# A change to a kernel

A Trainium2 kernel in Tile. Each change is traced through the code before it is run; then its result is given, and at the end why.

## The inputs

From the reference program:

~~~python
D_MODEL = 2048
BATCH = 1
SEQ = 256
DEPTH = 1
DEEPNORM_ALPHA = (2.0 * DEPTH) ** 0.25
DEEPNORM_BETA = (8.0 * DEPTH) ** -0.25
LN_EPS = 1e-5
RMS_EPS = 1e-6
ROPE_THETA = 10000.0
NEG_INF = -1e30
Q_BLOCK = 128
D_FF = 5632
FFN_RES_WEIGHT = 0.5
MLA_HEADS = 8
MLA_Q_RANK = 512
MLA_KV_RANK = 256
MLA_NOPE_DIM = 128
MLA_ROPE_DIM = 64
MLA_V_DIM = 128
NSA_HEADS = 8
NSA_KV_HEADS = 2
NSA_HEAD_DIM = 128
NSA_GROUP = NSA_HEADS // NSA_KV_HEADS
CMP_BLOCK = 32
CMP_STRIDE = 16
CMP_HIDDEN = 256
SEL_BLOCK = 64
SEL_TOPK = 16
WINDOW = 512
N_BRANCH = 3
FORCE_BONUS = 1e4
MIX_WIDTH = MLA_HEADS * MLA_V_DIM + NSA_HEADS * NSA_HEAD_DIM
NSA_KV_WIDTH = NSA_KV_HEADS * NSA_HEAD_DIM
IN_SIZES = (MLA_Q_RANK, MLA_KV_RANK, MLA_ROPE_DIM, NSA_HEADS * NSA_HEAD_DIM,
            NSA_KV_WIDTH, NSA_KV_WIDTH, NSA_KV_WIDTH, NSA_KV_WIDTH, NSA_KV_WIDTH, NSA_KV_WIDTH,
            N_BRANCH * NSA_HEADS)
IN_COLS = sum(IN_SIZES)
kernel_name = "hybrid_mla_nsa_macaron_deepnorm"
~~~

The reference program's inputs, by name, type and shape:

~~~text
x: float32 [1, 256, 2048]
ffn1_w_gate: float32 [1, 2048, 5632]
ffn1_w_up: float32 [1, 2048, 5632]
ffn1_w_down: float32 [1, 5632, 2048]
ln1_g: float32 [1, 2048]
ln1_b: float32 [1, 2048]
w_in: float32 [1, 2048, 3416]
mla_q_norm_g: float32 [1, 512]
mla_w_uq: float32 [1, 512, 1536]
mla_kv_norm_g: float32 [1, 256]
mla_w_ukv: float32 [1, 256, 2048]
nsa_gate_b: float32 [1, 24]
nsa_cmp_pe_k: float32 [1, 32, 128]
nsa_cmp_w1_k: float32 [1, 4096, 256]
nsa_cmp_w2_k: float32 [1, 256, 128]
nsa_cmp_pe_v: float32 [1, 32, 128]
nsa_cmp_w1_v: float32 [1, 4096, 256]
nsa_cmp_w2_v: float32 [1, 256, 128]
w_out: float32 [1, 2048, 2048]
ln2_g: float32 [1, 2048]
ln2_b: float32 [1, 2048]
ffn2_w_gate: float32 [1, 2048, 5632]
ffn2_w_up: float32 [1, 2048, 5632]
ffn2_w_down: float32 [1, 5632, 2048]
ln3_g: float32 [1, 2048]
ln3_b: float32 [1, 2048]
~~~

## The kernel

This version passes the check below. Parts that the changes do not touch are left out, as marked.

~~~python
import math
from contextlib import ExitStack
import numpy as np
import concourse.bass as bass
import concourse.tile as tile
from concourse import mybir
from concourse._compat import with_exitstack
from concourse.masks import make_identity
F32 = mybir.dt.float32
F32R = mybir.dt.float32r
AF = mybir.ActivationFunctionType
OP = mybir.AluOpType
AX = mybir.AxisListType
PSUM = bass.MemoryType.PSUM
P = 128
D = 2048
S = 256
NT = S // P
FF = 5632
KD = D // P
NCH = 512
ALPHA = 2.0 ** 0.25
LN_EPS = 1e-5
RMS_EPS = 1e-6
NEG = -1e30
HD = 128
QR, KVR, RD = 512, 256, 64
NCMP = 15
CB, CS = 32, 16
O_CKV, O_KR, O_Q, O_KC, O_KS, O_KW, O_G = 512, 768, 832, 1856, 2368, 2880, 3392
KT = 2
HEAD, SPARE = 8, 2
NM = 8
NW = 9
GATE, GATE7 = (0, 1, 2, 3, 4, 5, 6, 7), (2, 4, 5)
UP, UP7 = (0, 1, 3, 2, 4, 6, 5, 7), (1, 2, 4, 5)
LATE = (0, 3, 1, 6, 2, 4, 5, 7)
DOWN, DOWN7 = (4, 0, 1, 5, 2, 3, 6, 7), (0, 1, 2, 3)
FIRST = ("kn", "km", "lm", "ln")
DFF, DLAST, DTR, DEV, DLN, DSM = 4, 2, 7, 2, 4, 4
@with_exitstack
def layer(ctx: ExitStack, tc: tile.TileContext, a: dict, out: bass.AP):
    nc = tc.nc
    PE, V, A, G = nc.tensor, nc.vector, nc.scalar, nc.gpsimd
    const = ctx.enter_context(tc.tile_pool(name="const", bufs=1))
    rawp = ctx.enter_context(tc.tile_pool(name="rawp", bufs=5))
    sump = ctx.enter_context(tc.tile_pool(name="sump", bufs=3))
    hip = ctx.enter_context(tc.tile_pool(name="hip", bufs=6))
    lop = ctx.enter_context(tc.tile_pool(name="lop", bufs=6))
    tp = ctx.enter_context(tc.tile_pool(name="tp", bufs=16))
    work = ctx.enter_context(tc.tile_pool(name="work", bufs=2))
    att = ctx.enter_context(tc.tile_pool(name="att", bufs=1))
    stat = ctx.enter_context(tc.tile_pool(name="stat", bufs=3))
    bank = ctx.enter_context(tc.tile_pool(name="bank", bufs=8, space=PSUM))
    f = lambda t: t.bitcast(F32)
    W = {n: (a.get(n), (k // P) // KT, w) for n, (k, w) in _CHUNKS.items()}
    W2 = {n: (a[n + "_2"], (FF if "down" in n else D) // P // KT) for n in _PAIRED}
    def am(dt=F32):
        return att.tile([P, 8, P], dt, name="m", bufs=NM)
    def am2(dt=F32):
        m = am(dt)
        return m[:, 0:4, :], m[:, 4:8, :]
    def wk(shape):
        w = work.tile([P, NCH], F32, name="w", bufs=NW)
        if len(shape) == 3:
            return w[:, :shape[1] * shape[2]].rearrange("p (a b) -> p a b", a=shape[1])
        return w
    def bcast(src, n):
        return bass.AP(tensor=src.tensor, offset=src.offset, ap=[[0, P], [1, n]])
    def split(hi, lo, src):
        A.copy(hi, src)
        V.tensor_tensor(lo, src, f(hi), op=OP.subtract)
    def mm3(ps, x, wh, wl, first, last):
        xh, xl = x
        PE.matmul(ps, xh, wh, start=first, stop=False)
        PE.matmul(ps, xh, wl, start=False, stop=False)
        PE.matmul(ps, xl, wh, start=False, stop=last)
    lanes, now, flags, held = {}, [0], {}, [False]
    def until(*names):
        while any(n not in flags or flags[n] > now[0] for n in names):
            yield 1
    def flag(*name):
        flags[name] = now[0] + DEV
    def spawn(gen, lane=None):
        lanes.setdefault(lane if lane is not None else object(), []).append([now[0], gen])
    def steps():
        for q in list(lanes):
            while lanes[q] and lanes[q][0][0] <= now[0]:
                d = next(lanes[q][0][1], None)
                if d is not None:
                    lanes[q][0][0] = now[0] + d
                else:
                    lanes[q].pop(0)
                    if lanes[q]:
                        lanes[q][0][0] = now[0]
            if not lanes[q]:
                del lanes[q]
    def tick(n):
        for _ in range(n):
            now[0] += 1
            steps()
    def drain(*which):
        while any(q in lanes for q in which) if which else lanes:
            tick(1)
    turn = [0]
    def new_raw():
        turn[0] += 1
        return (sump if turn[0] % 8 >= 5 else rawp).tile([P, KT, NCH], F32, name="sum" if turn[0] % 8 >= 5 else "raw")
    ahead = {}
    def load(w, c, pc, spare=False):
        if (id(w), c, pc[0]) in ahead:
            return ahead.pop((id(w), c, pc[0]))
        ap, pairs, n = w[:3]
        paired = len(w) > 3
        k0, kn = pc[0], len(pc)
        assert pc == list(range(k0, k0 + kn)) and k0 // KT == pc[-1] // KT
        r0 = (c * pairs + k0 // KT) * P
        raw = new_raw()
        order = list(range(kn))
        if paired:
            r0 = (c // 2 * pairs + k0 // KT) * P
            src = w[3][r0:r0 + P].rearrange("p (i j n) -> p i j n", i=2, j=2)[:, :, c % 2, :]
            if c % 2:
                order = order[::-1]
            if kn < KT:
                at = k0 % KT if c % 2 == 0 else 1 - k0 % KT
                src = src[:, at:at + 1]
            nc.sync.dma_start(raw[:, :kn, :n], src)
        else:
            nc.sync.dma_start(raw[:, :kn, :n], ap[r0:r0 + P].rearrange("p (k n) -> p k n", k=KT)[:, k0 % KT:k0 % KT + kn])
        if spare:
            out = []
            for j in range(kn):
                hi, lo = (m.rearrange("p a b -> p (a b)")[:, :n] for m in am2(F32R))
                split(hi, lo, raw[:, j, :n])
                out.append((hi, lo))
            return [out[j] for j in order]
        hi = hip.tile([P, KT, NCH], F32R, name="whi")
        lo = lop.tile([P, KT, NCH], F32R, name="wlo")
        split(hi[:, :kn, :n], lo[:, :kn, :n], raw[:, :kn, :n])
        return [(hi[:, j, :n], lo[:, j, :n]) for j in order]
    def new_bank():
        return bank.tile([P, NCH], F32, name="bank")
    def gemm(x, w, c, ks, finish, head=0, tail=0, spare=0, first=KT, each=None, nxt=None):
        n = w[2]
        ps = [new_bank()[:, :n] for _ in range(NT)]
        pcs, i = [], 0
        while i < len(ks):
            step = first if i < KT else KT
            pcs.append(ks[i:i + step])
            i += step
        def go(t, pc, wp):
            for k, (hi, lo) in zip(pc, wp):
                mm3(ps[t], x(k, t), hi, lo, k == ks[0], k == ks[-1])
        mid = [pcs[i:i + 1] for i in range(head, len(pcs) - tail)]
        at = 0
        for r in ([pcs[:head]] if head else []) + mid + ([pcs[len(pcs) - tail:]] if tail else []):
            end = r[-1] is pcs[-1]
            held = []
            for pc in r:
                held.append((pc, load(w, c, pc, at == 0 and len(held) < spare)))
                go(0, *held[-1])
                if len(r) > 1:
                    tick(1)
            if end:
                if nxt:
                    ahead[id(nxt[0]), nxt[1], nxt[2]] = load(nxt[0], nxt[1], [nxt[2] + j for j in range(KT)])
                finish(0, ps[0])
            for h in held:
                go(1, *h)
                if len(r) > 1:
                    tick(1)
            if end:
                finish(1, ps[1])
            if len(r) == 1:
                tick(2)
            if each:
                each(at)
            at += 1
    def gemm2(x, xs, kps, seven, w, cp, finish, each=None, head=0, pre=None):
        src, pairs = W2[w]
        B, todo = {}, []
        s_at = [n for n, i in enumerate(kps) if i in seven]
        for i in kps:
            k, l = 2 * i, 2 * i + 1
            if i in seven:
                todo.append((i, [("p1", (k, 0), "kn"), ((0, 1), 3, "lm"), ((0, 0), (l, 0), "ln"), ("p5", 0, "t1"),
                                 ("p7", 2, "t3"), ("p6", 1, "t2"), ((1, 0), (l, 1), "t4")]))
            else:
                ops = {"kn": (k, 0), "lm": (l, 1), "ln": (l, 0), "km": (k, 1)}
                todo.append((i, [((t, ops[name][1]), (ops[name][0], t), name)
                                 for name in (FIRST if pre and not todo else ops) for t in range(NT)]))
        first, last = {}, {}
        for i, ops in todo:
            for o, op in enumerate(ops):
                first.setdefault(op[0], (i, o))
                last[op[0]] = (i, o)
        rest, heads = {}, []
        def weights(at, i):
            rows = src[(cp * pairs + i) * P:(cp * pairs + i + 1) * P]
            new = (lambda: rawp.tile([P, KT, NCH], F32, name="raw")) if seven else new_raw
            a_, b_ = new(), new()
            wt = {}
            def new_parts():
                if head and at == 0:
                    return [am(F32R).rearrange("p (k a) b -> p k (a b)", k=KT) for _ in range(2)]
                return hip.tile([P, KT, NCH], F32R, name="whi"), lop.tile([P, KT, NCH], F32R, name="wlo")
            def parts(v, names):
                n = len(names)
                hi, lw = new_parts()
                split(hi[:, :n], lw[:, :n], v[:, :n])
                for j in range(n):
                    wt[names[j]] = (hi[:, j], lw[:, j])
# ... lines 214 to 229 left out
            if i in seven:
                t13, t24 = (sump.tile([P, KT, NCH], F32, name="sum") for _ in range(2))
# ... lines 232 to 238 left out
        def mul(i, o, b, xp, name, wt):
            if b not in B:
                B[b] = new_bank()
            xp = sl(xs[i], xp) if isinstance(xp, int) else x(*xp)
            mm3(B[b], xp, *wt[name], first[b] == (i, o), last[b] == (i, o))
        for at, (i, ops) in enumerate(todo):
# ... lines 245 to 247 left out
            if at < head:
# ... lines 249 to 253 left out
                heads.append((i, ops, wt))
                if at == head - 1:
                    for i, ops, wt in heads:
                        for o, (b, xp, name) in enumerate(ops):
# ... lines 258 to 262 left out
            for o, (b, xp, name) in enumerate(ops):
                mul(i, o, b, xp, name, wt)
                if o == 3:
                    tick(1)
            if s_at and at == s_at[-1]:
                p1, q, u, z = (wk([P, NCH]) for _ in range(4))
                A.copy(p1, B["p1"])
                V.tensor_tensor(q, B["p6"], p1, op=OP.add)
                V.tensor_tensor(u, B["p7"], q, op=OP.add)
                V.tensor_tensor(q, B["p5"], q, op=OP.subtract)
                V.tensor_tensor(z, B["p5"], u, op=OP.subtract)
                rest = {(0, 0): p1, (0, 1): q, (1, 0): u, (1, 1): z}
            held[0] = bool(s_at) and s_at[0] - 1 <= at <= s_at[-1]
            tick(1)
            if each:
                each(at)
        for b in [(t, j) for t in range(NT) for j in range(2)]:
            if rest:
                V.tensor_tensor(rest[b], B[b], rest[b], op=OP.add)
            finish(*b, rest.get(b, B[b]))
    def new_T():
        return (tp.tile([P, 4, P], F32R, name="thi"), tp.tile([P, 4, P], F32R, name="tlo"))
    def sl(pair, j):
        return pair[0][:, j, :], pair[1][:, j, :]
    ident = const.tile([P, P], F32, name="ident")
    make_identity(nc, ident)
    y = [const.tile([P, D], F32, name=f"y{t}") for t in range(NT)]
    xT = {(kc, t): None for kc in range(4) for t in range(NT)}
    def sums(v):
        x11, x12, x21, x22 = v
        s = wk([P, 4, P])
        V.tensor_tensor(s[:, 0], x21, x22, op=OP.subtract)
        V.tensor_tensor(s[:, 1], s[:, 0], x11, op=OP.subtract)
        V.tensor_tensor(s[:, 2], x11, x21, op=OP.subtract)
        V.tensor_tensor(s[:, 3], s[:, 1], x12, op=OP.add)
        return s
    def parts(s):
        hl = am2(F32R)
        split(*hl, s)
        return hl
    xs0 = {}
    def load_x(k, n=2):
        raw = new_raw()[:, 0, :].rearrange("p (k n) -> p k n", k=KT)
        nc.sync.dma_start(raw[:, :n, :], a["xT"][k // KT * P:(k // KT + 1) * P, k % KT * S:(k % KT + n) * S]
                          .rearrange("p (k n) -> p k n", n=S))
        for t in range(NT):
            if k % 4 == 0:
                xT[k // 4, t] = new_T()
            hi, lo = xT[k // 4, t]
            j = k % 4
            split(hi[:, j:j + n, :], lo[:, j:j + n, :], raw[:, :n, t * P:(t + 1) * P])
        if k // KT in UP7:
            xs0[k // KT] = parts(sums([raw[:, j, t * P:(t + 1) * P] for t in range(NT) for j in range(2)]))
    def load_consts():
        c = {}
        kept = sum(w for n, w in _PACK if n[:2] != "w2")
        pack = const.tile([P, kept], F32, name="pack")
        nc.sync.dma_start(pack, a["pack"][:, :kept])
        at = 0
# ... lines 322 to 326 left out
        c["gate_b"] = const.tile([P, 24], F32, name="gate_b")
        G.dma_start(c["gate_b"], bcast(a["nsa_gate_b"], 24))
        z = const.tile([P, S], F32, name="cmask")
# ... lines 330 to 333 left out
        one = const.tile([P, NT, NCMP], F32, name="vmask")
        G.memset(one, 1.0)
        zero = const.tile([P, NT, NCMP], F32, name="nmask")
# ... lines 337 to 341 left out
        mh = const.tile([P, 1], F32, name="mhalf")
        G.memset(mh, -0.5)
        c["mhalf"] = mh
        return c
    def ffn(name, x, xs, done, begin=None, after=None, late=()):
        wg, wu, wd = (W[name + n] + (W2[name + n][0],) for n in ("_w_gate", "_w_up", "_w_down"))
        groups = [[0, 1, 2, 3], [4, 5, 6, 7], [8, 9, 10]]
        late = list(late)
        hT, hS, hs, sg = {}, {}, {}, {}
        def trans(cs, ready, want=()):
            for c in cs:
                v, sums_too = [], c in want
# ... lines 354 to 371 left out
        def gate(c0):
            def fin(t, j, r):
                A.activation(r, r, AF.Silu)
                sg[c0 + j, t] = r
            if c0:
                gemm2(x, xs, GATE, GATE7, name + "_w_gate", c0 // 2, fin)
                return
            def first(t, j, ps):
                sg[j, t] = wk([P, NCH])
                A.activation(sg[j, t], ps, AF.Silu)
            def rest(at):
                if begin and at == 7:
                    cst.update(load_consts())
# ... lines 385 to 388 left out
        def up(c0):
            def fin(t, j, r):
                hs[c0 + j, t] = sg[c0 + j, t]
                V.tensor_tensor(hs[c0 + j, t], r, sg[c0 + j, t], op=OP.mult)
            gemm2(x, xs, LATE if c0 in (4, 8) else UP, UP7, name + "_w_up", c0 // 2, fin, each=after if c0 == 0 else None)
            spawn(trans((c0, c0 + 1), now[0] + DFF, (0, 1, 4, 5, 9)), "T")
        def last():
            def fin(t, j, r):
                if j == 0:
                    A.activation(r, r, AF.Silu)
# ... lines 399 to 402 left out
            spawn(trans((10,), now[0] + DLAST), "T")
        def down(gi):
            grp = groups[gi]
            ks = list(range(grp[0] * 4, (grp[-1] + 1) * 4))
            xh = lambda k, t: sl(hT[k // 4, t], k % 4)
            def fin(t, n, ps):
                yc = y[t][:, n * NCH:(n + 1) * NCH]
                if gi == 0:
# ... lines 411 to 430 left out
    def rstd_of(v, eps):
        r = stat.tile([P, 1], F32, name="rstd")
        V.tensor_scalar(r, v, eps, None, op0=OP.add)
        G.tensor_tensor(r, r, cst["mhalf"], op=OP.pow)
        return r
    def ln_stats(t, n):
        if n == 0:
            st[t] = stat.tile([P, 4, 6], F32, name=f"bn{t}", bufs=1)
        V.bn_stats(st[t][:, n, :], y[t][:, n * NCH:(n + 1) * NCH])
    def norm_T(src, gcol, bcol, dst, k0):
        pt = new_bank().rearrange("p (a b) -> p a b", a=4)
        nj = src.shape[1] // P
        for j in range(nj):
            PE.transpose(pt[:, j, :], src[:, j * P:(j + 1) * P], ident)
        v = wk([P, 4, P])
        for j in range(nj):
            k = k0 + j
            if bcol is None:
                V.tensor_scalar(v[:, j, :], pt[:, j, :], gcol[:, k:k + 1], None, op0=OP.mult)
            elif j % 2:
                A.activation(v[:, j, :], pt[:, j, :], AF.Identity, bias=bcol[:, k:k + 1], scale=gcol[:, k:k + 1])
            else:
                V.tensor_scalar(v[:, j, :], pt[:, j, :], gcol[:, k:k + 1], bcol[:, k:k + 1], op0=OP.mult, op1=OP.add)
        split(dst[0][:, :nj, :], dst[1][:, :nj, :], v[:, :nj, :])
        return v
    def ln_rows(t, eps):
        mv = stat.tile([P, 2], F32, name="mv")
        V.bn_aggr(mv, st[t].rearrange("p a b -> p (a b)"))
        return mv[:, 0:1], rstd_of(mv[:, 1:2], eps)
    def ln(t, name, eps, x, xs=None):
        yc = [y[t][:, n * NCH:(n + 1) * NCH] for n in range(4)]
        with tc.high_priority():
            mu, r = ln_rows(t, eps)
            mr = stat.tile([P, 1], F32, name="mr")
            V.scalar_tensor_tensor(mr, mu, -1.0, r, op0=OP.mult, op1=OP.mult)
            for n in range(4):
                if n % 2 == 0:
                    V.tensor_scalar(yc[n], yc[n], mu, r, op0=OP.subtract, op1=OP.mult)
                else:
                    A.activation(yc[n], yc[n], AF.Identity, bias=mr, scale=r)
        yield DLN
        for n in range(4):
            x[n, t] = new_T()
            v = norm_T(yc[n], cst[name + "_g"], cst[name + "_b"], x[n, t], 4 * n)
            for j in range(2):
                if xs is not None and 2 * n + j in UP7:
                    xs.setdefault(2 * n + j, []).extend(v[:, 2 * j + i, :] for i in range(2))
            yield 1
    def ln_res(name, n):
        g, b = wk([P, NCH]), wk([P, NCH])
        G.dma_start(g, bcast(a[name + "_g"][0, n * NCH:(n + 1) * NCH], NCH))
        G.dma_start(b, bcast(a[name + "_b"][0, n * NCH:(n + 1) * NCH], NCH))
        for t in range(NT):
            yc = y[t][:, n * NCH:(n + 1) * NCH]
            V.tensor_tensor(yc, yc, g, op=OP.mult)
            V.tensor_tensor(yc, yc, b, op=OP.add)
    def ln_out(t, eps, gb):
        mu, r = ln_rows(t, eps)
        for n in range(4):
            cs = slice(n * NCH, (n + 1) * NCH)
            yc = y[t][:, cs]
            V.scalar_tensor_tensor(yc, yc, mu, gb[n][0], op0=OP.subtract, op1=OP.mult)
            V.scalar_tensor_tensor(yc, yc, r, gb[n][1], op0=OP.mult, op1=OP.add)
            nc.sync.dma_start(out[t * P:(t + 1) * P, cs], yc)
    cst = {}
    def begin(i):
        load_x(max(1, 2 * i), 2 if i else 1)
    def load_y(i):
        t, n = i // 4, i % 4
        nc.sync.dma_start(y[t][:, n * NCH:(n + 1) * NCH], a["x"][t * P:(t + 1) * P, n * NCH:(n + 1) * NCH])
    w0, ps0 = wk([P, NCH]), new_bank()
    V.memset(w0, 0.0)
    for _ in range(2):
        PE.matmul(ps0, w0[:, :P], w0, start=True, stop=True)
    load_x(0, 1)
    x1 = {}
    def done1(t, n):
        ln_stats(t, n)
        if n == 3:
            spawn(ln(t, "ln1", 4 * LN_EPS, x1))
            steps()
    ffn("ffn1", lambda k, t: sl(xT[k // 4, t], k % 4), xs0, done1, begin=begin, after=load_y)
    w_in = W["w_in"]
    xin = lambda k, t: sl(x1[k // 4, t], k % 4)
    KALL = list(range(KD))
    def rope(dst, ps, cos, sin, h, d):
        hf = d // 2
        u = wk([P, 4, HD])
        uv = u.rearrange("p a b -> p (a b)")[:, :h * d].rearrange("p (h d) -> p h d", h=h)
        cb = cos[:, None, :].broadcast_to([P, h, d])
        sb = sin[:, None, :].broadcast_to([P, h, d])
        V.tensor_tensor(dst, ps, cb, op=OP.mult)
        V.tensor_tensor(uv[:, :, :hf], ps[:, :, hf:], sb[:, :, :hf], op=OP.mult)
        V.tensor_tensor(uv[:, :, hf:], ps[:, :, :hf], sb[:, :, hf:], op=OP.mult)
        V.tensor_tensor(dst, dst, uv, op=OP.add)
    def rms(ps, n):
        junk = wk([P, NCH])
        ss = stat.tile([P, 1], F32, name="ss")
        A.activation(junk[:, :n], ps, AF.Square, accum_out=ss)
        v = stat.tile([P, 1], F32, name="ms")
        V.tensor_scalar(v, ss, 1.0 / n, None, op0=OP.mult)
        r = rstd_of(v, RMS_EPS)
        o = wk([P, NCH])
        V.tensor_scalar(o[:, :n], ps, r, None, op0=OP.mult)
        return o[:, :n]
    cq, ckv = {}, {}
    krT = att.tile([P, 2, NT, P], F32, name="krT")
    gates = att.tile([P, NT, 24], F32, name="gates")
    def fin_a(t, ps):
        def go():
            o = rms(ps, QR)
            yield DTR
            cq[t] = new_T()
            norm_T(o, cst["mla_q_norm_g"], None, cq[t], 0)
        spawn(go())
        steps()
    def fin_b(t, ps):
        def go():
            o = rms(ps[:, :KVR], KVR)
            kr = wk([P, 2, P])
            V.memset(kr, 0.0)
            rope(kr[:, 0:1, :RD], ps[:, KVR:KVR + RD].rearrange("p (h d) -> p h d", h=1), cst["cos64"][:, t, :],
                 cst["sin64"][:, t, :], 1, RD)
            V.tensor_copy(kr[:, 1, RD:], kr[:, 0, :RD])
            z = stat.tile([P, 24], F32, name="gz")
            V.tensor_tensor(z, ps[:, KVR + RD:KVR + RD + 24], cst["gate_b"], op=OP.add)
            A.activation(z, z, AF.Exp, scale=-1.0)
            V.tensor_scalar(z, z, 1.0, None, op0=OP.add)
            V.reciprocal(gates[:, t, :], z)
            yield DTR
            ckv[t] = new_T()
            norm_T(o, cst["mla_kv_norm_g"], None, ckv[t], 0)
            pt = new_bank().rearrange("p (a b) -> p a b", a=4)
            for j in range(2):
                PE.transpose(pt[:, j, :], kr[:, j, :], ident)
            A.copy(krT[:, :, t, :], pt[:, 0:2, :])
        spawn(go())
        steps()
    uq, ukv = W["mla_w_uq"], W["mla_w_ukv"]
    gemm(xin, w_in, 0, KALL, fin_a, head=HEAD, spare=SPARE, nxt=(W["w_in_b"], 0, 0))
    gemm(xin, W["w_in_b"], 0, KALL, fin_b, nxt=(w_in, 3, 0))
    def flat(t, h):
        return t.rearrange("p a b -> p (a b)").rearrange("p (h s) -> p h s", h=h)
    kcT, vcT = (flat(m, 2) for m in am2())
    def fin_c(t, ps):
        def go():
            kt = wk([P, 4, HD])
            pv = ps.rearrange("p (h d) -> p h d", h=4)
            rope(kt[:, 0:2, :], pv[:, 0:2, :], cst["cos128"][:, t, :], cst["sin128"][:, t, :], 2, HD)
            A.copy(kt[:, 2:4, :], pv[:, 2:4, :])
            yield DTR
            pt = new_bank().rearrange("p (a b) -> p a b", a=4)
            for j in range(4):
                PE.transpose(pt[:, j, :], kt[:, j, :], ident)
            A.copy(kcT[:, :, t * P:(t + 1) * P], pt[:, 0:2, :])
            A.copy(vcT[:, :, t * P:(t + 1) * P], pt[:, 2:4, :])
            flag("c", t)
        spawn(go())
        steps()
    gemm(xin, w_in, 3, KALL, fin_c, nxt=(uq, 2, 0))
    mix = {}
    def softmax(s, K, valid, gate, nh):
        mx = stat.tile([P, 4], F32, name="mx")
        V.tensor_reduce(mx[:, :nh], s, axis=AX.X, op=OP.max, negate=True)
        sm = stat.tile([P, 4], F32, name="sm")
        for h in range(nh):
            if valid is None:
                A.activation(s[:, h, :], s[:, h, :], AF.Exp, bias=mx[:, h:h + 1], accum_out=sm[:, h:h + 1])
            else:
                A.activation(s[:, h, :], s[:, h, :], AF.Exp, bias=mx[:, h:h + 1])
        if valid is not None:
            V.tensor_tensor(s, s, valid[:, None, :].broadcast_to([P, nh, K]), op=OP.mult)
            V.tensor_reduce(sm[:, :nh], s, axis=AX.X, op=OP.add)
        rs = stat.tile([P, 4], F32, name="rs")
        V.tensor_scalar(rs[:, :nh], sm[:, :nh], 1e-30, None, op0=OP.max)
        V.reciprocal(rs[:, :nh], rs[:, :nh])
        if gate is not None:
            V.tensor_tensor(rs[:, :nh], rs[:, :nh], gate, op=OP.mult)
        if K > P:
            for h in range(nh):
                A.mul(s[:, h, :], s[:, h, :], rs[:, h:h + 1])
        else:
            V.tensor_tensor(s, s, rs[:, :nh, None].broadcast_to([P, nh, K]), op=OP.mult)
    def causal(ps, t, nh, scale, gate):
        K = (t + 1) * P
# ... lines 616 to 624 left out
        for b in range(t + 1):
            for h in range(nh):
                PE.transpose(pv[:, b, h, :], sv[:, h, b * P:(b + 1) * P], ident)
        pT = wk([P, NCH])
        A.copy(pT[:, :nh * K], pt[:, :nh * K])
        yield DEV
        return pT[:, :nh * K].rearrange("p (b h q) -> p b h q", b=t + 1, h=nh)
    MSC = float((HD + RD) ** -0.5)
    NSC = float(HD ** -0.5)
    qrT = []
    def fin_qr(t, ps):
        def go():
            qt = wk([P, NCH])
            qv = qt.rearrange("p (h d) -> p h d", d=RD)
            rope(qv, ps.rearrange("p (h d) -> p h d", d=RD), cst["cos64"][:, t, :], cst["sin64"][:, t, :], 8, RD)
            yield DTR
            pt = new_bank().rearrange("p (a b) -> p a b", a=4)
            for j in range(4):
                PE.transpose(pt[:, j, :], qt[:, j * P:(j + 1) * P], ident)
            A.copy(qrT[t], pt)
            flag("mr", t)
        spawn(go(), f"mlar{t}")
        steps()
    def mla_proj(g, nxt):
        qnT, knT, vm = (am2() for _ in range(3))
        knT = [k.rearrange("p (h t) q -> p h t q", h=2) for k in knT]
        def fin_q(t, ps):
            def go():
                qt = wk([P, 4, HD])
                A.copy(qt, ps.rearrange("p (h d) -> p h d", h=4))
                yield DTR
                pt = new_bank().rearrange("p (a b) -> p a b", a=4)
                for j in range(4):
                    PE.transpose(pt[:, j, :], qt[:, j, :], ident)
                A.copy(qnT[t], pt)
                flag("mq", g, t)
            spawn(go(), f"mla{g}q{t}")
            steps()
        def fin_kv(hp):
            def fin(t, ps):
                def go():
                    pv = ps.rearrange("p (h d) -> p h d", h=2)
                    kt = wk([P, 2, HD])
                    A.copy(kt, pv[:, :, 0:HD])
                    A.copy(vm[t][:, 2 * hp:2 * hp + 2, :], pv[:, :, HD:])
                    yield DTR
                    pt = new_bank().rearrange("p (a b) -> p a b", a=4)
                    for j in range(2):
                        PE.transpose(pt[:, j, :], kt[:, j, :], ident)
                    A.copy(knT[hp][:, :, t, :], pt[:, 0:2, :])
                    flag("mk", g, hp, t)
                spawn(go(), f"mla{g}k{hp}{t}")
                steps()
            return fin
        gemm(lambda k, t: sl(cq[t], k), uq, g, list(range(4)), fin_q, nxt=(ukv, 2 * g, 0))
        for hp in range(2):
            gemm(lambda k, t: sl(ckv[t], k), ukv, 2 * g + hp, list(range(2)), fin_kv(hp),
                 nxt=nxt if hp else (ukv, 2 * g + 1, 0))
        return g, qnT, knT, vm
    def mla_att(g, qnT, knT, vm):
        def unit(t, h0, nh):
            K = (t + 1) * P
            yield from until(("mr", t), ("mq", g, t))
            for hp in range(h0 // 2, (h0 + nh) // 2):
                yield from until(*[("mk", g, hp, b) for b in range(t + 1)])
            ps = new_bank()
            for h in range(nh):
                hh = h0 + h
                o = ps[:, h * K:(h + 1) * K]
                PE.matmul(o, qnT[t][:, hh, :], knT[hh // 2][:, hh % 2].rearrange("p t q -> p (t q)")[:, :K], start=True,
                          stop=False)
                PE.matmul(o, qrT[t][:, 2 * g + hh // 2, :], krT[:, hh % 2].rearrange("p t q -> p (t q)")[:, :K],
                          start=False, stop=True)
            pT = yield from causal(ps[:, :nh * K], t, nh, MSC, None)
            po = new_bank().rearrange("p (a b) -> p a b", a=4)
            for h in range(nh):
                for b in range(t + 1):
                    PE.matmul(po[:, h, :], vm[b][:, h0 + h, :], pT[:, b, h, :], start=b == 0, stop=b == t)
            if (g, t) not in mix:
                mix[g, t] = new_T()
            split(mix[g, t][0][:, h0:h0 + nh, :], mix[g, t][1][:, h0:h0 + nh, :], po[:, :nh, :])
        for i, (t, h0, nh) in enumerate(((1, 0, 2), (1, 2, 2), (0, 0, 4))):
            spawn(unit(t, h0, nh), "AB"[i % 2])
    kT, vv = {}, {}
    def new_kv(n):
        k, v = am2()
        kT[n] = flat(k, 2)
        vv[n] = [v[:, 2 * t:2 * t + 2, :] for t in range(NT)]
    def fin_kv2(n):
        def fin(t, ps):
            def go():
                pv = ps.rearrange("p (h d) -> p h d", h=4)
                kt = wk([P, 4, HD])
                rope(kt[:, 0:2, :], pv[:, 0:2, :], cst["cos128"][:, t, :], cst["sin128"][:, t, :], 2, HD)
                A.copy(vv[n][t], pv[:, 2:4, :])
                yield DTR
                pt = new_bank().rearrange("p (a b) -> p a b", a=4)
                for j in range(2):
                    PE.transpose(pt[:, j, :], kt[:, j, :], ident)
                A.copy(kT[n][:, :, t * P:(t + 1) * P], pt[:, 0:2, :])
                flag(n, t)
            spawn(go(), f"kv{n}{t}")
            steps()
        return fin
    qTs = {}
    def q_proj(g, nxt):
        def fin(t, ps):
            def go():
                qt = wk([P, 4, HD])
                rope(qt, ps.rearrange("p (h d) -> p h d", h=4), cst["cos128"][:, t, :], cst["sin128"][:, t, :], 4, HD)
                yield DTR
                pt = new_bank().rearrange("p (a b) -> p a b", a=4)
                for j in range(4):
                    PE.transpose(pt[:, j, :], qt[:, j, :], ident)
                if t == 0:
                    qTs[g, 0], qTs[g, 1] = am2()
                A.copy(qTs[g, t], pt)
                flag("q", g, t)
            spawn(go(), f"q{g}{t}")
            steps()
        gemm(xin, w_in, 1 + g, KALL, fin, nxt=nxt)
    kcmpT = att.tile([P, 2, 16], F32, name="kcmpT")
    vcmp = att.tile([16, 2, HD], F32, name="vcmp")
    def compress(src, n):
        yield from until(("c", 0), ("c", 1))
        blk = [wk([P, NCH]).rearrange("p (l h i) -> p l h i", l=CS, h=2) for _ in range(2)]
        sv = src.rearrange("p h (i l) -> p l h i", l=CS)
        for o in range(2):
            pe = cst["pe_" + n][:, o * CS:(o + 1) * CS]
            V.memset(blk[o][:, :, :, NCMP:], 0.0)
            for h in range(2):
                V.tensor_tensor(blk[o][:, :, h, :NCMP], sv[:, :, h, o:o + NCMP],
                                pe[:, :, None].broadcast_to([P, CS, NCMP]), op=OP.add)
        yield 2
        pa = new_bank()
        w1 = a["nsa_cmp_w1_" + n]
        for l0 in range(0, CB, 4):
            raw = rawp.tile([P, KT, NCH], F32, name="raw")
            rv = raw.rearrange("p k n -> p (k n)").rearrange("p (l n) -> p l n", l=4)
            nc.sync.dma_start(rv, w1[l0 // 4 * P:(l0 // 4 + 1) * P].rearrange("p (l n) -> p l n", l=4))
            for j in range(4):
                l = l0 + j
                PE.matmul(pa[32 * j:32 * j + 32, :256], blk[l // CS][:, l % CS].rearrange("p h i -> p (h i)"),
                          rv[:, j, :], start=l0 == 0, stop=l0 + 4 == CB, tile_position=(0, 32 * j))
            yield 2
        hs, w2 = wk([P, NCH]), wk([P, 2, P])
        nc.sync.dma_start(w2.rearrange("p m d -> p (m d)"), cst["w2_" + n])
        A.copy(hs[:, :256], pa[:, :256])
        yield 4
        pt = new_bank().rearrange("p (a b) -> p a b", a=4)
        for m in range(2):
            PE.transpose(pt[:, m, :], hs[:, m * P:(m + 1) * P], ident)
        hid = att.tile([P, 2, 32], F32, name="hid", bufs=1)
        x = stat.tile([P, 2, 32], F32, name="gx", bufs=2)
        u = stat.tile([P, 2, 32], F32, name="gu", bufs=2)
        V.tensor_reduce(x, pt[:, 0:2, :].rearrange("p m (j c) -> p m c j", j=4), axis=AX.X, op=OP.add)
        V.tensor_tensor(u, x, x, op=OP.mult)
        V.tensor_tensor(u, u, x, op=OP.mult)
        V.scalar_tensor_tensor(u, u, 0.044715, x, op0=OP.mult, op1=OP.add)
        A.activation(u, u, AF.Tanh, scale=math.sqrt(2.0 / math.pi))
        V.tensor_scalar(u, u, 1.0, 0.5, op0=OP.add, op1=OP.mult)
        V.tensor_tensor(hid, u, x, op=OP.mult)
        yield 4
        po = new_bank().rearrange("p (a b) -> p a b", a=4)
        if n == "k":
            for m in range(2):
                PE.matmul(po[:, 0, :32], w2[:, m, :], hid[:, m, :], start=m == 0, stop=m == 1)
            V.tensor_copy(kcmpT.rearrange("p h i -> p (h i)"), po[:, 0, :32])
            flag("kcmp")
        else:
            for h in range(2):
                for m in range(2):
                    PE.matmul(po[:16, h, :], hid[:, m, h * 16:(h + 1) * 16], w2[:, m, :], start=m == 0, stop=m == 1)
            V.tensor_copy(vcmp, po[:16, 0:2, :])
            flag("vcmp")
    def nsa_att(g):
        pcTs = {}
        def cmp(t):
            yield from until(("q", g, t), ("kcmp",))
            qT = qTs[g, t]
            ps = new_bank().rearrange("p (a b) -> p a b", a=4)
            for h in range(4):
                PE.matmul(ps[:, h, :NCMP], qT[:, h, :], kcmpT[:, g, :NCMP], start=True, stop=True)
            pc = work.tile([P, 4, NCMP], F32, name="pc")
            V.scalar_tensor_tensor(pc, ps[:, :, :NCMP], NSC,
                                   cst["neg"][:, t, :][:, None, :].broadcast_to([P, 4, NCMP]), op0=OP.mult, op1=OP.add)
            softmax(pc, NCMP, cst["valid"][:, t, :], gates[:, t, 4 * g:4 * g + 4], 4)
            yield DSM
            pt = new_bank().rearrange("p (a b) -> p a b", a=4)
            for h in range(4):
                PE.transpose(pt[:NCMP, h, :], pc[:, h, :], ident)
            pcTs[t] = wk([P, 4, P])[:NCMP]
            V.tensor_copy(pcTs[t], pt[:NCMP])
            flag("pc", g, t)
        def unit(t, h0, nh):
            K = (t + 1) * P
            yield from until(("q", g, t), *[("sel", b) for b in range(t + 1)])
            qT = qTs[g, t]
            for bi, n in ((1, "sel"), (2, "win")):
                yield from until(*[(n, b) for b in range(t + 1)])
                ps = new_bank()
                for h in range(nh):
                    PE.matmul(ps[:, h * K:(h + 1) * K], qT[:, h0 + h, :], kT[n][:, g, :K], start=True, stop=True)
                gc = gates[:, t, bi * 8 + 4 * g + h0:bi * 8 + 4 * g + h0 + nh]
                pT = yield from causal(ps[:, :nh * K], t, nh, NSC, gc)
                if bi == 1:
                    yield from until(("pc", g, t), ("vcmp",))
                    po = new_bank().rearrange("p (a b) -> p a b", a=4)
                    pov = po[:, :nh, :].rearrange("p h q -> p (h q)")
                    PE.matmul(pov, vcmp[:NCMP, g, :], pcTs[t][:, h0:h0 + nh, :].rearrange("p h q -> p (h q)"), start=True,
                              stop=False)
                for b in range(t + 1):
                    PE.matmul(pov, vv[n][b][:, g, :], pT[:, b].rearrange("p h q -> p (h q)"), start=False,
                              stop=bi == 2 and b == t)
            if (2 + g, t) not in mix:
                mix[2 + g, t] = new_T()
            split(mix[2 + g, t][0][:, h0:h0 + nh, :], mix[2 + g, t][1][:, h0:h0 + nh, :], po[:, :nh, :])
        spawn(cmp(0), "A")
        spawn(cmp(1), "B")
        for i, (t, h0, nh) in enumerate(((0, 0, 4), (1, 0, 2), (1, 2, 2))):
            spawn(unit(t, h0, nh), "AB"[(g + i) % 2])
    def mixer(k, t):
        return sl(mix[k // 4, t], k % 4)
    def out_fin(t, ps, n, first):
        cs = slice(n * NCH, (n + 1) * NCH)
        if first:
            V.scalar_tensor_tensor(y[t][:, cs], y[t][:, cs], ALPHA, ps, op0=OP.mult, op1=OP.add)
        else:
            V.tensor_tensor(y[t][:, cs], ps, y[t][:, cs], op=OP.add)
    def out_proj(ks, ns, first):
        for n in ns:
            gemm(mixer, W["w_out"], n, ks, lambda t, ps: out_fin(t, ps, n, first))
    x2, xs2 = {}, {}
    def out_last(ks, ns):
        held = {}
        for t in range(NT):
            for n in ns:
                ps = new_bank()
                if t == 0:
                    held[n] = [(ks[i:i + KT], load(W["w_out"], n, ks[i:i + KT])) for i in range(0, len(ks), KT)]
                for pc, wp in held[n]:
                    for k, (hi, lo) in zip(pc, wp):
                        mm3(ps, mixer(k, t), hi, lo, k == ks[0], k == ks[-1])
                    tick(1)
                out_fin(t, ps, n, False)
                ln_stats(t, n)
            spawn(ln(t, "ln2", LN_EPS, x2, xs2))
            steps()
    qrT += am2()
    gemm(lambda k, t: sl(cq[t], k), uq, 2, list(range(4)), fin_qr, nxt=(uq, 0, 0))
    mla_att(*mla_proj(0, (w_in, 4, 0)))
    spawn(compress(kcT, "k"), "C")
    spawn(compress(vcT, "v"), "C")
    new_kv("sel")
    gemm(xin, w_in, 4, KALL, fin_kv2("sel"), each=lambda i: ln_res("ln1", i // 2) if i % 2 else None,
         nxt=(w_in, 1, 0))
    q_proj(0, (uq, 1, 0))
    mla_att(*mla_proj(1, (w_in, 5, 0)))
    new_kv("win")
    gemm(xin, w_in, 5, KALL, fin_kv2("win"), nxt=(w_in, 2, 0))
    nsa_att(0)
    q_proj(1, (W["w_out"], 0, 0))
    nsa_att(1)
    out_proj(list(range(8)), range(4), True)
    out_proj(list(range(8, 12)), range(4), False)
    drain()
    for n in range(1):
        gemm(mixer, W["w_out"], n, list(range(12, 16)),
             lambda t, ps: (out_fin(t, ps, n, False), ln_stats(t, n)))
    out_last(list(range(12, 16)), (1, 2, 3))
    gb3 = []
    def done3(t, n):
        ln_stats(t, n)
        if n == 3:
            if t == 0:
                for m in range(4):
                    gt = rawp.tile([P, KT, NCH], F32, name="raw") if m < 3 else None
                    g, b = (gt[:, 0, :], gt[:, 1, :]) if m < 3 else (wk([P, NCH]), wk([P, NCH]))
                    nc.sync.dma_start(g, bcast(a["ln3_g"][0, m * NCH:(m + 1) * NCH], NCH))
                    nc.sync.dma_start(b, bcast(a["ln3_b"][0, m * NCH:(m + 1) * NCH], NCH))
                    gb3.append((g, b))
            ln_out(t, 4 * LN_EPS, gb3)
    def sum2(i):
        xs2[i] = parts(sums(xs2[i]))
    ffn("ffn2", lambda k, t: sl(x2[k // 4, t], k % 4), xs2, done3,
        late=[lambda i=i: sum2(i) for i in UP7] + [lambda n=n: ln_res("ln2", n) for n in range(4)])
    drain()
def _rope_tables(d):
    half = d // 2
    inv = np.float32(10000.0) ** (-np.arange(half, dtype=np.float32) * np.float32(2.0 / d))
    ang = np.arange(S, dtype=np.float32)[:, None] * inv.astype(np.float32)[None, :]
    c, s = np.cos(ang).astype(np.float32), np.sin(ang).astype(np.float32)
    return np.concatenate([c, c], 1), np.concatenate([-s, s], 1)
_PACK = (("cos128", 256), ("sin128", 256), ("cos64", 128), ("sin64", 128), ("ln1_g", 16), ("ln1_b", 16), ("ln2_g", 16),
         ("ln2_b", 16), ("mla_q_norm_g", 4), ("mla_kv_norm_g", 2), ("pe_k", 32), ("pe_v", 32), ("w2_k", 256), ("w2_v", 256))
_CHUNKS = {"w_in": (D, NCH), "w_in_b": (D, 344), "mla_w_uq": (QR, NCH), "mla_w_ukv": (KVR, NCH), "w_out": (D, NCH)}
for _n in ("ffn1", "ffn2"):
    _CHUNKS.update({f"{_n}_w_gate": (D, NCH), f"{_n}_w_up": (D, NCH), f"{_n}_w_down": (FF, NCH), f"{_n}_gu": (D, NCH)})
_PAIRED = {f"{_n}_{_s}": _m for _n in ("ffn1", "ffn2")
           for _s, _m in (("w_gate", 10), ("w_up", 10), ("w_down", 4), ("gu", 2))}
def kernel(**inputs):
    import concourse.bacc as bacc
    from concourse.bass_utils import run_bass_kernel_spmd
    arr = {k: np.ascontiguousarray(v) for k, v in inputs.items()}
    w = arr["w_in"]
    cols = {"w_in": [(0, O_CKV), (O_Q, O_G)], "w_in_b": [(O_CKV, O_Q), (O_G, O_G + 24)]}
    arr.update({n: np.concatenate([w[:, :, i:j] for i, j in c], 2) for n, c in cols.items()})
    uq = arr["mla_w_uq"].reshape(1, QR, 8, HD + RD)
    arr["mla_w_uq"] = np.concatenate([uq[..., :HD].reshape(1, QR, -1), uq[..., HD:].reshape(1, QR, -1)], 2)
    for n in ("ffn1", "ffn2"):
        arr[n + "_gu"] = np.concatenate([arr[f"{n}_w_{s}"][:, :, 10 * NCH:] for s in ("gate", "up")], 2)
    for n, (k, c) in _CHUNKS.items():
        v = arr[n][0].reshape(k // (KT * P), KT, P, -1, c)
        v = v.transpose(3, 0, 2, 1, 4)
        if n in _PAIRED:
            m = _PAIRED[n]
            u = v[:m].reshape(m // 2, 2, -1, P, KT, c).transpose(0, 2, 3, 4, 1, 5)
            u = np.stack([u[..., 0, 0, :], u[..., 1, 1, :], u[..., 1, 0, :], u[..., 0, 1, :]], 3)
            arr[n + "_2"] = np.ascontiguousarray(u).reshape(-1, 2 * KT * c)
            del arr[n]
        else:
            arr[n] = np.ascontiguousarray(v).reshape(-1, KT * c)
    for n in ("k", "v"):
        v = arr[f"nsa_cmp_w1_{n}"].reshape(CB // 4, 4, P, 256)
        arr[f"nsa_cmp_w1_{n}"] = np.ascontiguousarray(v.transpose(0, 2, 1, 3)).reshape(-1, 4 * 256)
    x = arr["x"][0]
    arr["x"] = x
    arr["xT"] = np.ascontiguousarray(x.T.reshape(-1, KT, P, S).transpose(0, 2, 1, 3)).reshape(-1, KT * S)
    tab = {n: v for d in (HD, RD) for n, v in zip((f"cos{d}", f"sin{d}"), _rope_tables(d))}
    def by_partition(n):
        if n[:2] == "pe":
            return arr.pop("nsa_cmp_" + n)[0].T
        v = tab[n] if n in tab else arr.pop("nsa_cmp_" + n)[0] if n[:2] == "w2" else arr[n].reshape(-1, 1)
        return v.reshape(-1, P, v.shape[1]).transpose(1, 0, 2).reshape(P, -1)
    arr["pack"] = np.ascontiguousarray(np.concatenate([by_partition(n) for n, _ in _PACK], 1))
    for n in ("mla_q_norm_g", "mla_kv_norm_g"):
        del arr[n]
    nc = bacc.Bacc("TRN2", target_bir_lowering=False, num_devices=1, dynamic_dma_scratch_size=2048)
    aps, maps = {}, {}
    for n, v in arr.items():
        maps[f"in_{n}"] = v
        aps[n] = nc.dram_tensor(f"in_{n}", v.shape, mybir.dt.from_np(v.dtype), kind="ExternalInput").ap()
    o = nc.dram_tensor("out_0", (S, D), F32, kind="ExternalOutput").ap()
    with tile.TileContext(nc) as tc:
        with tc.manual_schedule(engines={mybir.EngineType.PE, mybir.EngineType.SP}):
            layer(tc, aps, o)
    r = run_bass_kernel_spmd(nc, [maps], core_ids=[0])
    return r.results[0]["out_0"].reshape(1, S, D)
~~~

## The check

Each version is built for the chip and then run in the instruction-level simulator with its race detector on. The run must end, and the outputs must be finite and agree with the reference within bounds. A version can fail by a data race, a semaphore race, a deadlock, NaN or inf, wrong values, a read of memory that it has not written, or a refusal by the build. The simulator fills memory that was never written with NaN and refuses most reads of bytes that still belong to an earlier tile. Tile gives a tile its slot at its first write; tiles of one tag take their slots in the order in which the code first writes them, while other ready work may be reordered; a deadlock over slots is found when the kernel is built.

## Change 1, to the kernel above

~~~diff
--- before.py
+++ after.py
@@ -29,13 +29,14 @@
 CB, CS = 32, 16
 O_CKV, O_KR, O_Q, O_KC, O_KS, O_KW, O_G = 512, 768, 832, 1856, 2368, 2880, 3392
 KT = 2
-HEAD, SPARE = 8, 2
 NM = 8
 NW = 9
 GATE, GATE7 = (0, 1, 2, 3, 4, 5, 6, 7), (2, 4, 5)
 UP, UP7 = (0, 1, 3, 2, 4, 6, 5, 7), (1, 2, 4, 5)
 LATE = (0, 3, 1, 6, 2, 4, 5, 7)
 DOWN, DOWN7 = (4, 0, 1, 5, 2, 3, 6, 7), (0, 1, 2, 3)
+WIN, WIN7 = (0, 1, 2, 3, 4, 6, 5, 7), (4, 5)
+WOUT, WOUT7 = (0, 1, 3, 2), (1, 2)
 FIRST = ("kn", "km", "lm", "ln")
 DFF, DLAST, DTR, DEV, DLN, DSM = 4, 2, 7, 2, 4, 4
 @with_exitstack
@@ -54,7 +55,7 @@
     bank = ctx.enter_context(tc.tile_pool(name="bank", bufs=8, space=PSUM))
     f = lambda t: t.bitcast(F32)
     W = {n: (a.get(n), (k // P) // KT, w) for n, (k, w) in _CHUNKS.items()}
-    W2 = {n: (a[n + "_2"], (FF if "down" in n else D) // P // KT) for n in _PAIRED}
+    W2 = {n: (a[n + "_2"], _CHUNKS[n][0] // P // KT) for n in _PAIRED}
     def am(dt=F32):
         return att.tile([P, 8, P], dt, name="m", bufs=NM)
     def am2(dt=F32):
@@ -177,7 +178,7 @@
             if each:
                 each(at)
             at += 1
-    def gemm2(x, xs, kps, seven, w, cp, finish, each=None, head=0, pre=None):
+    def gemm2(x, xs, kps, seven, w, cp, finish, each=None, head=0, pre=None, nxt=None):
         src, pairs = W2[w]
         B, todo = {}, []
         s_at = [n for n, i in enumerate(kps) if i in seven]
@@ -276,6 +277,8 @@
             tick(1)
             if each:
                 each(at)
+        if nxt:
+            ahead[id(nxt[0]), nxt[1], nxt[2]] = load(nxt[0], nxt[1], [nxt[2] + j for j in range(KT)])
         for b in [(t, j) for t in range(NT) for j in range(2)]:
             if rest:
                 V.tensor_tensor(rest[b], B[b], rest[b], op=OP.add)
@@ -457,7 +460,7 @@
         mv = stat.tile([P, 2], F32, name="mv")
         V.bn_aggr(mv, st[t].rearrange("p a b -> p (a b)"))
         return mv[:, 0:1], rstd_of(mv[:, 1:2], eps)
-    def ln(t, name, eps, x, xs=None):
+    def ln(t, name, eps, x, xs, want, now_too):
         yc = [y[t][:, n * NCH:(n + 1) * NCH] for n in range(4)]
         with tc.high_priority():
             mu, r = ln_rows(t, eps)
@@ -473,8 +476,11 @@
             x[n, t] = new_T()
             v = norm_T(yc[n], cst[name + "_g"], cst[name + "_b"], x[n, t], 4 * n)
             for j in range(2):
-                if xs is not None and 2 * n + j in UP7:
-                    xs.setdefault(2 * n + j, []).extend(v[:, 2 * j + i, :] for i in range(2))
+                if 2 * n + j in want:
+                    u = xs.setdefault(2 * n + j, [])
+                    u.extend(v[:, 2 * j + i, :] for i in range(2))
+                    if now_too and len(u) == 4:
+                        xs[2 * n + j] = parts(sums(u))
             yield 1
     def ln_res(name, n):
         g, b = wk([P, NCH]), wk([P, NCH])
@@ -503,11 +509,11 @@
     for _ in range(2):
         PE.matmul(ps0, w0[:, :P], w0, start=True, stop=True)
     load_x(0, 1)
-    x1 = {}
+    x1, xs1 = {}, {}
     def done1(t, n):
         ln_stats(t, n)
         if n == 3:
-            spawn(ln(t, "ln1", 4 * LN_EPS, x1))
+            spawn(ln(t, "ln1", 4 * LN_EPS, x1, xs1, WIN7, True))
             steps()
     ffn("ffn1", lambda k, t: sl(xT[k // 4, t], k % 4), xs0, done1, begin=begin, after=load_y)
     w_in = W["w_in"]
@@ -567,8 +573,6 @@
         spawn(go())
         steps()
     uq, ukv = W["mla_w_uq"], W["mla_w_ukv"]
-    gemm(xin, w_in, 0, KALL, fin_a, head=HEAD, spare=SPARE, nxt=(W["w_in_b"], 0, 0))
-    gemm(xin, W["w_in_b"], 0, KALL, fin_b, nxt=(w_in, 3, 0))
     def flat(t, h):
         return t.rearrange("p a b -> p (a b)").rearrange("p (h s) -> p h s", h=h)
     kcT, vcT = (flat(m, 2) for m in am2())
@@ -587,7 +591,9 @@
             flag("c", t)
         spawn(go())
         steps()
-    gemm(xin, w_in, 3, KALL, fin_c, nxt=(uq, 2, 0))
+    gemm2(xin, xs1, WIN, WIN7, "w_in_a", 0, lambda t, j, r: (fin_c if j else fin_a)(t, r), head=4,
+          nxt=(W["w_in_b"], 0, 0))
+    gemm(xin, W["w_in_b"], 0, KALL, fin_b, nxt=(w_in, 2, 0))
     mix = {}
     def softmax(s, K, valid, gate, nh):
         mx = stat.tile([P, 4], F32, name="mx")
@@ -646,7 +652,9 @@
         spawn(go(), f"mlar{t}")
         steps()
     def mla_proj(g, nxt):
-        qnT, knT, vm = (am2() for _ in range(3))
+        qnT, knT = (am2() for _ in range(2))
+        m = am() if g == 0 else sump.tile([P, KT, NCH], F32, name="sum").rearrange("p k (a b) -> p (k a) b", b=P)
+        vm = m[:, 0:4, :], m[:, 4:8, :]
         knT = [k.rearrange("p (h t) q -> p h t q", h=2) for k in knT]
         def fin_q(t, ps):
             def go():
@@ -742,7 +750,7 @@
                 flag("q", g, t)
             spawn(go(), f"q{g}{t}")
             steps()
-        gemm(xin, w_in, 1 + g, KALL, fin, nxt=nxt)
+        gemm(xin, w_in, g, KALL, fin, nxt=nxt)
     kcmpT = att.tile([P, 2, 16], F32, name="kcmpT")
     vcmp = att.tile([16, 2, HD], F32, name="vcmp")
     def compress(src, n):
@@ -851,47 +859,58 @@
             V.scalar_tensor_tensor(y[t][:, cs], y[t][:, cs], ALPHA, ps, op0=OP.mult, op1=OP.add)
         else:
             V.tensor_tensor(y[t][:, cs], ps, y[t][:, cs], op=OP.add)
-    def out_proj(ks, ns, first):
-        for n in ns:
-            gemm(mixer, W["w_out"], n, ks, lambda t, ps: out_fin(t, ps, n, first))
-    x2, xs2 = {}, {}
-    def out_last(ks, ns):
+    x2, xs2, xs3 = {}, {}, {}
+    late_mix = lambda k, t: mixer(k + 8, t)
+    def mix_sums(i):
+        v = []
+        for t in range(NT):
+            hi, lo = mix[2 + i // KT, t]
+            u = wk([P, 2, P])
+            js = slice(i % KT * KT, (i % KT + 1) * KT)
+            V.tensor_tensor(u, f(hi[:, js, :]), f(lo[:, js, :]), op=OP.add)
+            v += [u[:, j] for j in range(KT)]
+        xs3[i] = parts(sums(v))
+    def out_last(w, ks):
         held = {}
         for t in range(NT):
-            for n in ns:
+            for n in range(2):
                 ps = new_bank()
                 if t == 0:
-                    held[n] = [(ks[i:i + KT], load(W["w_out"], n, ks[i:i + KT])) for i in range(0, len(ks), KT)]
+                    held[n] = [(ks[i:i + KT], load(w, n, ks[i:i + KT])) for i in range(0, len(ks), KT)]
                 for pc, wp in held[n]:
                     for k, (hi, lo) in zip(pc, wp):
-                        mm3(ps, mixer(k, t), hi, lo, k == ks[0], k == ks[-1])
+                        mm3(ps, late_mix(k, t), hi, lo, k == ks[0], k == ks[-1])
                     tick(1)
-                out_fin(t, ps, n, False)
-                ln_stats(t, n)
-            spawn(ln(t, "ln2", LN_EPS, x2, xs2))
+                out_fin(t, ps, 2 + n, False)
+                ln_stats(t, 2 + n)
+            spawn(ln(t, "ln2", LN_EPS, x2, xs2, UP7, False))
             steps()
     qrT += am2()
-    gemm(lambda k, t: sl(cq[t], k), uq, 2, list(range(4)), fin_qr, nxt=(uq, 0, 0))
-    mla_att(*mla_proj(0, (w_in, 4, 0)))
     spawn(compress(kcT, "k"), "C")
     spawn(compress(vcT, "v"), "C")
     new_kv("sel")
-    gemm(xin, w_in, 4, KALL, fin_kv2("sel"), each=lambda i: ln_res("ln1", i // 2) if i % 2 else None,
-         nxt=(w_in, 1, 0))
+    gemm(xin, w_in, 2, KALL, fin_kv2("sel"), each=lambda i: ln_res("ln1", i // 2) if i % 2 else None, nxt=(uq, 2, 0))
+    gemm(lambda k, t: sl(cq[t], k), uq, 2, list(range(4)), fin_qr, nxt=(uq, 0, 0))
+    mla_att(*mla_proj(0, (w_in, 0, 0)))
     q_proj(0, (uq, 1, 0))
-    mla_att(*mla_proj(1, (w_in, 5, 0)))
+    mla_att(*mla_proj(1, (w_in, 3, 0)))
     new_kv("win")
-    gemm(xin, w_in, 5, KALL, fin_kv2("win"), nxt=(w_in, 2, 0))
+    gemm(xin, w_in, 3, KALL, fin_kv2("win"), nxt=(w_in, 1, 0))
     nsa_att(0)
     q_proj(1, (W["w_out"], 0, 0))
     nsa_att(1)
-    out_proj(list(range(8)), range(4), True)
-    out_proj(list(range(8, 12)), range(4), False)
-    drain()
-    for n in range(1):
-        gemm(mixer, W["w_out"], n, list(range(12, 16)),
-             lambda t, ps: (out_fin(t, ps, n, False), ln_stats(t, n)))
-    out_last(list(range(12, 16)), (1, 2, 3))
+    for n in range(4):
+        gemm(mixer, W["w_out"], n, list(range(8)), lambda t, ps: out_fin(t, ps, n, True),
+             each=lambda i: mix_sums(1) if n == 3 and i == 2 else None)
+    def mixed(at):
+        if at == 0:
+            drain()
+            mix_sums(2)
+    def fin_o(t, n, r):
+        out_fin(t, r, n, False)
+        ln_stats(t, n)
+    gemm2(late_mix, xs3, WOUT, WOUT7, "w_out_a", 0, fin_o, each=mixed)
+    out_last(W["w_out_b"], list(range(8)))
     gb3 = []
     def done3(t, n):
         ln_stats(t, n)
@@ -917,18 +936,23 @@
     return np.concatenate([c, c], 1), np.concatenate([-s, s], 1)
 _PACK = (("cos128", 256), ("sin128", 256), ("cos64", 128), ("sin64", 128), ("ln1_g", 16), ("ln1_b", 16), ("ln2_g", 16),
          ("ln2_b", 16), ("mla_q_norm_g", 4), ("mla_kv_norm_g", 2), ("pe_k", 32), ("pe_v", 32), ("w2_k", 256), ("w2_v", 256))
-_CHUNKS = {"w_in": (D, NCH), "w_in_b": (D, 344), "mla_w_uq": (QR, NCH), "mla_w_ukv": (KVR, NCH), "w_out": (D, NCH)}
+_CHUNKS = {"w_in": (D, NCH), "w_in_b": (D, 344), "mla_w_uq": (QR, NCH), "mla_w_ukv": (KVR, NCH), "w_out": (D // 2, NCH),
+           "w_in_a": (D, NCH), "w_out_a": (D // 2, NCH), "w_out_b": (D // 2, NCH)}
 for _n in ("ffn1", "ffn2"):
     _CHUNKS.update({f"{_n}_w_gate": (D, NCH), f"{_n}_w_up": (D, NCH), f"{_n}_w_down": (FF, NCH), f"{_n}_gu": (D, NCH)})
 _PAIRED = {f"{_n}_{_s}": _m for _n in ("ffn1", "ffn2")
-           for _s, _m in (("w_gate", 10), ("w_up", 10), ("w_down", 4), ("gu", 2))}
+           for _s, _m in (("w_gate", 10), ("w_up", 10), ("w_down", 4), ("gu", 2))} | {"w_in_a": 2, "w_out_a": 2}
 def kernel(**inputs):
     import concourse.bacc as bacc
     from concourse.bass_utils import run_bass_kernel_spmd
     arr = {k: np.ascontiguousarray(v) for k, v in inputs.items()}
     w = arr["w_in"]
-    cols = {"w_in": [(0, O_CKV), (O_Q, O_G)], "w_in_b": [(O_CKV, O_Q), (O_G, O_G + 24)]}
+    cols = {"w_in": [(O_Q, O_KC), (O_KS, O_G)], "w_in_a": [(0, O_CKV), (O_KC, O_KS)],
+            "w_in_b": [(O_CKV, O_Q), (O_G, O_G + 24)]}
     arr.update({n: np.concatenate([w[:, :, i:j] for i, j in c], 2) for n, c in cols.items()})
+    w = arr["w_out"]
+    h = D // 2
+    arr.update({"w_out": w[:, :h], "w_out_a": w[:, h:, :h], "w_out_b": w[:, h:, h:]})
     uq = arr["mla_w_uq"].reshape(1, QR, 8, HD + RD)
     arr["mla_w_uq"] = np.concatenate([uq[..., :HD].reshape(1, QR, -1), uq[..., HD:].reshape(1, QR, -1)], 2)
     for n in ("ffn1", "ffn2"):
~~~

### Trace

1. The diff, in order.
 - Constants: HEAD and SPARE go; WIN, WIN7, WOUT and WOUT7 come.
 - W2: the pair count is taken from `_CHUNKS`.
 - gemm2: a `nxt` preload (tags raw/sum, whi, wlo) before the finish loop.
 - ln: `want`/`now_too`, which may make xs pairs (tags w, m).
 - Projections: w_in chunk 0 and kc/vc become one paired gemm2 over w_in_a with head=4; w_in chunks are renumbered.
 - mla_proj: vm for g=1 moves to a "sum" tile.
 - Output projection: rows 0-1023 by gemm, then w_out_a by gemm2 with mix_sums, then w_out_b by out_last.
 - Host: w_in, w_in_a, w_out, w_out_a and w_out_b are sliced; `_CHUNKS` and `_PAIRED` grow.

2. Host layout of w_in. w_in is now columns 832..1856 (1024) and 2368..3392 (1024), so chunks 0 and 1 are q, 2 is ks/vs and 3 is kw/vw. q_proj uses `g`, sel uses 2, win uses 3: they match. w_in_a is 0..512 and 1856..2368, 1024 columns, two chunks; j=0 goes to fin_a and j=1 to fin_c. It agrees.

3. Host layout of w_out. w_out has 1024 rows, hence 4 pairs, and chunks n = 0..3, read with ks 0..7. w_out_a is rows 1024.. and columns 0..1023, as a pair of chunks; `late_mix` adds 8 to k. w_out_b is the same rows and columns 1024.., consumed as `out_fin(t, ps, 2 + n, False)`. For paired names `arr[n]` is deleted, but W uses `a.get(n)`. W2 pairs: 2048/128/2 = 8 for w_in_a, 4 for w_out_a, and 22 for w_down as before. No shape fault.

4. mix_sums(1): `mix[2 + 1 // 2, t]` = mix[2,t], js = 2:4, which is k = 10, 11, and late_mix(2), late_mix(3) name the same. mix_sums(2): mix[3,t], js 0:2, k = 12, 13. The order of v is (t0,j0), (t0,j1), (t1,j0), (t1,j1), as load_x gives it. Could mix[2,t] be incomplete at n=3, i=2? Between the spawns of nsa_att(0) and that call lie q_proj(1), 8 pieces of 2 ticks, then three gemms of 4 pieces and over two pieces more: about 16 + 24 + 4 = 44 ticks. Lane A has leftover mla units, cmp(0) with DSM 4, and two units of about 12 each; about 33 by count, with part of causal left out. It appears to fit.

5. w_in_a banks: by the end of at=3 four B banks are held, and at=4 (kp 4) adds p1, p5, p6, p7, for all 8. Whether the head passes tick enough lies in lines left out of gemm2; no finding is drawn from it. Its weights: at=0 takes `am` tiles, at=1..3 take whi/wlo tiles, and the split into calls is partly left out.

6. w_out_a: WOUT (0,1,3,2), s_at = [1,3]. At at=0 four B banks are open and `mixed` calls `drain()`. Each nsa lane holds at most po plus one of ps/pt, two lanes make 4, so 4 + 4 = 8 banks. ps is evacuated by engines that need no later PE instruction. That closes. `held[0]` stays True after at=3, yet ffn2's first gemm2 sets it anew; the printed code has no reader between.

7. vm for g=1: "sum" has 3 slots; one is held until mla_att(1) units have run, leaving two for new_raw, whose tiles die at their split. No lasting hold. Engines: vm is written by `A.copy` and read by PE, both legal on SBUF. The mix_sums add has two SBUF inputs, both starting at partition 0.

8. ln statistics: fin_o calls ln_stats for n = 0, 1 for each t, creating st[t] at n=0; out_last supplies 2 and 3. Four entries exist before bn_aggr. Closed.

9. out_last, weights. The line is `held[n] = [(ks[i:i + KT], load(w, n, ks[i:i + KT])) for i in range(0, len(ks), KT)]` under `if t == 0`. ks = range(8), so i = 0, 2, 4, 6: 4 loads per n. n runs over 0 and 1: 8 loads in all. w_out_b has no `ahead` entry, `spare` is False and w has 3 fields, so each load ends in `hip.tile(... name="whi")` and `lop.tile(... name="wlo")`. The pools have `bufs=6` each, and the diff leaves those lines alone. The old call had 4 ks, so 2 loads for each of 3 n: 6 tiles, an exact fit.

10. Are any of the 8 released early? Each tile is read by matmuls in pass t=0 and again in t=1, through `for pc, wp in held[n]`. By hand:
 - t=0, n=0: tiles 1-4 written; matmuls on pieces 0..3.
 - t=0, n=1: tiles 5 and 6 take the last slots once older gemm weights are gone. Tile 7 (ks 4, 5) and tile 8 (ks 6, 7) need a slot.
 - The oldest holder, tile 1, has its last reader in t=1, n=0, piece 0.

11. Could PE run that t=1 matmul first? PE is under `manual_schedule`, so it keeps code order: the t=0, n=1 matmuls on tiles 7 and 8 come before every t=1 matmul. The split that writes tile 7 waits for tile 1's release, that waits for the t=1 matmul, and that stands behind the t=0 matmul that reads tile 7. This is a cycle. The split is on ScalarE (hi) and VectorE (lo), and reordering those engines cannot free a slot. The raw tiles die at the split and play no part.

12. Weighing. The w_out_b cycle holds on every schedule and depends on no left-out line: 8 live weight tiles against 6 slots, with PE order fixed. The ln timing in step 5 is open but weaker. The forecast is that the build finds a deadlock over the whi/wlo slots in out_last.

Verdict before the run: it deadlocks (chance of passing: 4 in 100).

### Result

The version deadlocked.

~~~text
DeadlockException: Deadlock detected!
Tile whi_9427 (needed by I-9429, InstTensorCopy from kernel.py::72) is waiting for a slot of tag 'whi' (without tag= or offset=, a tile's tag is its name) of pool 'hip' (bufs=6); all of that tag's slots are held by whi_9364, whi_9370, whi_9376, whi_9382, whi_9415, whi_9421.
Tile sum_9711 (needed by I-9713, InstDMACopy from kernel.py::229) is waiting for a slot of tag 'sum' (without tag= or offset=, a tile's tag is its name) of pool 'sump' (bufs=3); all of that tag's slots are held by sum_9425, sum_9431, sum_9660.
If the tiles on a line above must be live at the same time, raise bufs= for their tag or give some of them another tag.
  line 992, in kernel: with tile.TileContext(nc) as tc:
~~~

## Trying a fix

Steps 9 to 11 found it. The first line of the message is their tile 7: whi_9427 waits while whi_9364, 9370, 9376 and 9382 (n = 0) and whi_9415 and 9421 (n = 1) hold `bufs=6`. The second line, about "sum", likely follows from raw tiles stuck before the blocked splits.

~~~diff
--- before.py
+++ after.py
@@ -877,5 +877,6 @@
                 ps = new_bank()
                 if t == 0:
-                    held[n] = [(ks[i:i + KT], load(w, n, ks[i:i + KT])) for i in range(0, len(ks), KT)]
+                    held[n] = [(ks[i:i + KT], load(w, n, ks[i:i + KT], n == 0 and i < 2 * KT))
+                               for i in range(0, len(ks), KT)]
                 for pc, wp in held[n]:
                     for k, (hi, lo) in zip(pc, wp):
~~~

Two of the eight loads take the `spare` path, so six pairs remain in whi/wlo, an exact fit. The spare loads need four "m" tiles of `NM = 8`; after `drain()` only the two of `xs3` should still be in use, and their readers precede out_last on PE. Raw tiles then die at their splits. No space is added. The risks are a holder of "m" in a left-out line, and a slot or value fault in ffn2 that the deadlock hid. Chance of passing: 77 in 100.

The patched version passed the check.

The run confirms that the deadlock is gone and the bounds hold; the patched version was not run on a chip. It does not show how many `m` tiles were in use. The patch cures the fault and keeps the whole change. It gives up four `m` slots until the `t == 1` readers, for which later `m` tiles may wait. Raising `bufs` of `hip` and `lop` to 8 is another place, untested for space.

## Why change 1 failed

The rule comes from the code and the message: tiles of one tag that must be live at once may not outnumber its `bufs` when the reader that frees a slot stands, in PE's fixed order, behind a reader of the tile that waits. Before the change, three values of `n` with two loads each filled the slots exactly.

On a chip. The build stops while the instructions are being ordered, so no program exists and nothing reaches a chip.

The trace in hindsight. The forecast of a deadlock was right, and steps 9 to 11 decided it. Step 11's "play no part" holds for the cycle only: the raws of the blocked splits likely fill two of the three `sum` slots that the message lists. Step 4's "16 + 24 + 4 = 44 ticks" is false: `each(at)` follows `tick(2)`, so i = 2 is reached after three pieces, which gives 6 and a total of 46. Its lane total of about 33, step 6's bank count and step 5 rest partly on left-out lines. The deadlock settles none of these. The patched version keeps the same lines, and its pass shows that none of them fails the check there.

To carry over. When a loop that holds loaded weight tiles for a second pass is given new trip counts, multiply loads per chunk by chunks held and compare with `bufs` of each tag, with PE kept in code order.
